# A change to a kernel

A Trainium2 kernel in raw Bass. Each change is traced through the code before it is run; then its result is given, and at the end why.

## The inputs

From the reference program:

~~~python
D_MODEL = 1024
BATCH = 1
SEQ = 256
DEPTH = 2
DEC_BATCH = 8
DEC_SEQ = 1
PAST_LEN = 2048
PAGE_SIZE = 128
GDN_HEADS = 4
GDN_DK = 128
GDN_DV = 128
GDN_CONV = 4
MLA_HEADS = 8
MLA_Q_LORA = 256
MLA_KV_LORA = 128
MLA_NOPE = 64
MLA_ROPE = 32
MLA_VDIM = 64
ROPE_BASE = 10000.0
ATTN_BLOCK = 128
ML_HEADS = 4
ML_DK = 64
ML_DV = 128
CHUNK = 64
D_FF = 2816
FFN_CONV = 3
NORM_EPS = 1e-6
GDN_QK = GDN_HEADS * GDN_DK
GDN_V = GDN_HEADS * GDN_DV
GDN_QKV = 2 * GDN_QK + GDN_V
MLA_QHEAD = MLA_NOPE + MLA_ROPE
MLA_V = MLA_HEADS * MLA_VDIM
MLA_SCALE = MLA_QHEAD ** -0.5
ML_QK = ML_HEADS * ML_DK
ML_V = ML_HEADS * ML_DV
ML_QKV = 2 * ML_QK + ML_V
IN_SIZES = (GDN_QKV, GDN_HEADS, GDN_HEADS, GDN_V, MLA_Q_LORA, MLA_KV_LORA, MLA_ROPE, ML_QKV, ML_HEADS, ML_HEADS, ML_V, 3 * D_MODEL)
IN_WIDTH = sum(IN_SIZES)
kernel_name = 'hybrid_gdn_mla_mlstm_convffn_step'
~~~

The reference program's inputs, by name, type and shape:

~~~text
x_prompt: float32 [1, 256, 1024]
x_sample: float32 [8, 1, 1024]
cache_kv_latent: float32 [2, 160, 128, 128]
cache_k_rope: float32 [2, 160, 128, 32]
state_gdn_conv: float32 [2, 8, 3, 1536]
state_gdn_S: float32 [2, 8, 4, 128, 128]
state_mlstm_C: float32 [2, 8, 4, 64, 128]
state_mlstm_n: float32 [2, 8, 4, 64]
state_mlstm_m: float32 [2, 8, 4]
state_ffn_conv: float32 [2, 8, 2, 2816]
page_table: int32 [8, 16]
norm1_g: float32 [2, 1024]
w_in: float32 [2, 1024, 7088]
gdn_conv_w: float32 [2, 4, 1536]
gdn_A_log: float32 [2, 4]
gdn_dt_bias: float32 [2, 4]
gdn_norm_g: float32 [2, 128]
mla_q_norm_g: float32 [2, 256]
mla_w_uq: float32 [2, 256, 768]
mla_kv_norm_g: float32 [2, 128]
mla_w_uk: float32 [2, 128, 512]
mla_w_uv: float32 [2, 128, 512]
ml_b_i: float32 [2, 4]
ml_b_f: float32 [2, 4]
ml_norm_g: float32 [2, 128]
w_branch_a: float32 [2, 512, 1024]
w_branch_b: float32 [2, 512, 1024]
w_branch_c: float32 [2, 512, 1024]
w_out: float32 [2, 1024, 1024]
norm2_g: float32 [2, 1024]
ffn_w_up: float32 [2, 1024, 5632]
ffn_conv_w: float32 [2, 3, 2816]
ffn_conv_b: float32 [2, 2816]
ffn_w_down: float32 [2, 2816, 1024]
final_norm_g: float32 [1024]
~~~

## The kernel

This version passes the check below. Parts that the changes do not touch are left out, as marked.

~~~python
from contextlib import ExitStack
import numpy as np
import concourse.bass as bass
from concourse import mybir
F32 = mybir.dt.float32
I32 = mybir.dt.int32
U32 = mybir.dt.uint32
ALU = mybir.AluOpType
ACT = mybir.ActivationFunctionType
AX_X = mybir.AxisListType.X
P = 128
D, KT = 1024, 8
L = 2
TP, NB = 256, 8
# ... lines 15 to 18 left out
FFC = 22
# ... lines 20 to 22 left out
NR = 16
# ... lines 24 to 28 left out
SLOTS = 8
N_IN = 33
UNITS = N_IN + 24 + 12 + 8 + 2 * FFC + FFC
C_ID, C_ONE, C_INC, C_LVL = 0, 128, 256, 384
# ... lines 33 to 44 left out
GATE, BRANCH = 2 * N_IN, 2 * N_IN + 6
# ... lines 46 to 59 left out
EARLY = early_products()
PIECES = [e for e in EARLY for _ in e[2]]
LAST_PIECE = [k + 1 == len(PIECES) or PIECES[k + 1] != e for k, e in enumerate(PIECES)]
STREAM = [2, 3, 4, 5, 0, 1, *range(6, 34)] + [h for e in EARLY for h in e[2]] + [h for n in range(8) for h in branch(n, 1)]
STREAM += list(range(GATE + 72, 2 * UNITS))
assert sorted(STREAM) == list(range(2 * UNITS))
ROWS_AT = STREAM.index(0) // 2
assert STREAM[2 * ROWS_AT:2 * ROWS_AT + 2] == [0, 1]
def schedule():
    s, piece = [], [0]
    def add(name, n=1, reader="A", first=0):
        s.extend((name, i, reader) for i in range(first, first + n))
    def half(n):
        for _ in range(n):
            name, i, _, reader = PIECES[piece[0]]
            if LAST_PIECE[piece[0]]:
                s.append((name, i, reader))
            piece[0] += 1
# ... lines 78 to 92 left out
        half(1)
    add("vn0"); half(1); add("s1"); add("o0"); add("ks", 1, "V"); half(1); add("vn1"); half(1); add("o1"); add("s2", 1, "V")
    add("bcM", 4, "V"); half(1); add("bcI", 4, "V"); half(1)
    add("mkT", 2); add("mvT", 2); add("sk", 1, "V"); add("mqk", 2, "V"); add("os", 1, "V"); half(2)
    add("mn0"); add("mc1"); half(2)
    add("out", 4, "V"); half(1); add("na"); add("out", 4, "V", 4); half(1)
    add("mn1"); add("mc2", 1, "V"); half(3)
    s.extend(("bcN", i, "V") for i in (2, 3, 4, 5, 1, 0)); half(2)
    add("mkvT"); add("mvvT", 1, "V"); half(2)
    add("mout", 4, "V"); half(1); add("mq"); add("md"); add("em", 1, "V"); add("mo"); half(3); add("nc", 1, "V"); half(1)
    add("uq", 8, "V"); add("bcK", 4, "V")
    add("uk", 4); add("uv", 2); add("ql")
# ... lines 105 to 135 stand in the diff
        mixed = name == "l2" or mixed and name != "wb"
        for e in ([first_page[name, i]] if (name, i) in first_page else []) + [(name, i)]:
            if e in bank_of:
                continue
            if e[0] == "lsum":
                held.discard(bank_of["ss", e[1]])
            first, n = (0, 8) if not mixed else (6, 2) if name in early else (0, 6)
            turn[n] = (turn[n] + 1) % n
            while first + turn[n] in held:
                turn[n] = (turn[n] + 1) % n
            b = first + turn[n]
            bank_of[e], before[e], user[b] = b, user.get(b), e
            if e[0] == "ss":
                held.add(b)
    return bank_of, before, user
BANK_OF, BEFORE, LAST_USER = turn_banks()
# ... lines 152 to 158 stand in the diff
    page_max=2, powers_turned=2, page_scored=6, ctx_added=2, page_sums=2, par_loaded=16, prow_loaded=64, packed=1, probs=2, probs_raw=2, qk_squares=1, q_nope=8, query_zeros=1,
    l2_root=1, na_root=1, query_blocks=1, row_e=1, row_ea=1,
    row_ln=1, row_m=1, row_m0=1, row_u=1, rows_act=1, rows_dve=1, s_decayed=8, s_loaded=16,
    sample_pads=1, window_zero=1, sconv=1, sconv_tanh=1, silu=13, st_ckv=16, st_conv=16, st_ffn=16,
    st_kr=16, st_m=16, st_pc=32, st_ps=16, st_sc=128, st_sn=32, st_sa=64, st_sb=64, scores_packed=2, solve_clear=1, v_diag=1, z_tanh=4,
)
class Region:
    def __init__(self, arena, at, end):
        self.arena, self.at, self.end = arena, at, end
    def take(self, n, p=P):
        a = self.at
        self.at += n
# ... lines 171 to 175 left out
def build(nc, a):
    with ExitStack() as ctx:
        arena = ctx.enter_context(nc.sbuf_tensor("arena", [P, ARENA], F32))
# ... lines 179 to 184 left out
        ring = fix.take(SLOTS * 1024)
# ... lines 186 to 210 left out
        ident = const[:, C_ID:C_ID + 128]
# ... lines 212 to 239 left out
        to_rows = ident.rearrange("p (h n) -> p h n", h=4)
# ... lines 241 to 297 left out
        ss = r.take3(8, 384)
        lat = [arena[:, ml_at + 2048 * n:ml_at + 2048 * (n + 1)] for n in range(2)] + [r.take(2048) for _ in range(2)]
        paged_at = r.at
        r = Region(arena, s_at + 4096, ARENA)
        ltt = r.take(4096).rearrange("p (t i n) -> p t i n", t=2, i=4)
        ql_at = r.at
        r.take(288)
        ql_pad = arena[:, ql_at:ql_at + 256].rearrange("p (g s m) -> p g s m", g=2, s=4)
# ... lines 306 to 308 left out
        lat += [r.take(2048) for _ in range(4)]
# ... lines 310 to 314 left out
        ppt, cx = (arena[:, rot_at + 512 * i:rot_at + 512 * (i + 1)] for i in range(2))
# ... lines 316 to 327 left out
        w_landed = [sem(f"w_landed{i}") for i in range(SLOTS)]
        runs, landed, total = [], [], [0] * SLOTS
        for u in range(L * UNITS):
            i, j = STREAM[2 * (u % UNITS)], STREAM[2 * (u % UNITS) + 1]
            runs.append([(i, 0, 2)] if u and i % 2 == 0 and j == i + 1 else [(i, 0, 1), (j, 1, 1)])
            total[u % SLOTS] += 16 * len(runs[-1]) if u else 16
            landed.append(total[u % SLOTS])
        w_started, first_half = sem("w_started"), sem("first_half")
        out_ready = sem("out_ready")
        read_by = {"A": sem("read_by_scalar"), "V": sem("read_by_vector")}
# ... lines 338 to 351 left out
        NOUT = len(SCHED)
        def at(l, name, k):
            return signal[name], l * SIGNALS[name] + k
        def up(name, n=1):
            given[name] += n
            return signal[name], n
        def out(l, name, i=0):
            return out_ready, l * NOUT + WHERE[name, i] + 1
        def evac(l, name, i=0):
            reader, k = RANK[name, i]
            return read_by[reader], l * len(READS[reader]) + k + 1
        reads = {"A": 0, "V": 0}
        def read(name, i=0):
            reader, k = RANK[name, i]
            assert reads[reader] == k, (name, i, READS[reader][reads[reader]])
            reads[reader] += 1
            return read_by[reader], 1
        def bank(name, i=0):
# ... lines 370 to 375 stand in the diff
        def heads(ap, n):
            return ap.rearrange("p (h n) -> p h n", n=n)
        OWN = dict(act=400, dve=500, pool=120)
        def stepper(eng, which, l):
            count = [0]
            def link(ins):
                count[0] += 1
                ins.then_inc(own[which], 1)
                eng.wait_ge(own[which], l * OWN[which] + count[0])
            def close():
                assert count[0] < OWN[which]
                eng.sem_inc(own[which], OWN[which] - count[0])
            return link, close
        block = ctx.enter_context(nc.Block())
        @block.sync
        def _(sp):
# ... lines 392 to 397 stand in the diff
                if u == 1:
                    for i in range(2, 4):
# ... lines 400 to 405 stand in the diff
                        load_x(1)
                        continue
                    sp.dma_start(ring[:, slot + 512 * at_:slot + 512 * (at_ + n)],
                                 units[u // UNITS * UNITS + h // 2][:, 512 * (h % 2):512 * (h % 2 + n)]).then_inc(w_landed[u % SLOTS], 16)
            for k, n in ((0, 2), (2, 2), (4, 1)):
                sp.wait_ge(last_norm, k + n)
                sp.dma_start(a["y"][:, TT * k:TT * (k + n)], hn[:, k:k + n, :].rearrange("p k n -> p (k n)")).then_inc(y_out, 16)
            sp.wait_ge(y_out, 80)
        @block.tensor
        def _(pe):
            for l in range(L):
                order, tile = [0], [0]
# ... lines 418 to 429 left out
                def in_order(name, i=0):
                    assert SCHED[order[0]][:2] == (name, i), (SCHED[order[0]], name, i)
                    order[0] += 1
                def claim(name, i=0, *operands):
                    in_order(name, i)
                    return open_bank(name, i, *operands)
                def weights(dst, rhs, k, start=True, stop=True, needs=()):
                    for j in range(k):
                        if j < len(needs) and needs[j]:
                            pe.wait_ge(*needs[j])
                        unit, part = divmod(l * UNITS * 8 + tile[0], 8)
                        slot = unit % SLOTS
# ... lines 442 to 453 left out
                def key_weights(b, rhs, start, stop):
                    for j in range(4):
                        unit, part = divmod(l * UNITS * 8 + tile[0], 8)
                        slot = unit % SLOTS
# ... lines 458 to 473 left out
                piece, early = [0], [None]
                def half(n):
                    for _ in range(n):
                        k = piece[0]
                        name, i, parts, _ = PIECES[k]
                        first = k == 0 or LAST_PIECE[k - 1]
                        if (name, i) == ("wa", 0):
                            pe.wait_ge(*evac(l, "bcN", 5))
                        if (name, i) == ("wc", 0):
                            pe.wait_ge(*evac(l, "bcK", 3))
                        if first:
                            early[0] = open_bank(name, i)
                        rhs = oa if name == "wa" else oc if name == "wc" else hn if first else hn[:, 4:8, :]
                        if (name, i) == ("pa", 1):
                            mm = key_weights(early[0], rhs, first, LAST_PIECE[k])
                        else:
                            mm = weights(early[0][:, 0:TT], rhs, 4, first, LAST_PIECE[k])
                        if LAST_PIECE[k]:
                            in_order(name, i)
                            mm.then_inc(out_ready, 1)
                        piece[0] += 1
                def total(name, k):
                    pe.wait_ge(*at(l, "norm_sum", k))
                    b = claim(name)
                    nc.tensor.matmul(b[:, 0:TT], ones, nsum, start=True, stop=True).then_inc(out_ready, 1)
                project("pq", 0, raw, needs=each("norm_raw", 0))
# ... lines 500 to 511 left out
                project("pq", 2, hn, needs=each("hidden_norm", 0))
# ... lines 513 to 524 left out
                for c_ in range(NCH):
                    for q, row in enumerate((R_G, R_B, R_KD, R_BEG, R_W, R_WK)):
                        mm = nc.tensor.transpose(b[:, (c_ * 6 + q) * 4:(c_ * 6 + q) * 4 + 4],
                                                 rows[0:4, row, c_ * P:(c_ + 1) * P], ident[0:4, 0:4])
                mm.then_inc(out_ready, 1)
                def spread(name, h, row, first=0, last=TT):
                    b = claim(name, h)
                    s = 32 * h
                    nc.tensor.matmul(b[:, 0:last - first], ident[s:s + 4, s + h:s + h + 1].to_broadcast((4, P)),
# ... lines 534 to 540 left out
                for i in range(8):
                    h, r_ = (i + 4) % 4, i < 4
                    mm = nc.tensor.matmul(b[32 * h:32 * h + 32, 0:TT], pick[:, 7 - r_:39 - r_], l2sq[:, h + 4 * r_, :],
# ... lines 544 to 546 left out
                def lengths(i):
                    b = claim("bcL", i)
                    s, r_ = 32 * (i % 4), i // 4
                    nc.tensor.matmul(b[:, 0:TT], ident[s:s + 2, s + r_:s + r_ + 1].to_broadcast((2, P)), l2row[s:s + 2],
# ... lines 551 to 560 left out
                for c_ in range(NCH):
                    b = claim("kT", c_, ("bcL", 7))
                    for h in range(NH):
                        mm = nc.tensor.transpose(b[:, h * P:(h + 1) * P], qkv[:, 4 + h, c_ * P:(c_ + 1) * P], ident)
                    mm.then_inc(out_ready, 1)
                for i in range(8):
                    c_, h = divmod(i, NH)
                    b = claim("aq", i, ("bcB", h), ("bcL", h))
                    nc.tensor.matmul(heads(b[:, 0:256], P), qkv[:, 4 + h, c_ * P:(c_ + 1) * P],
# ... lines 570 to 579 left out
                for c_ in range(NCH):
                    b = claim("vT", c_)
                    for h in range(NH):
                        mm = nc.tensor.transpose(b[:, h * P:(h + 1) * P], qkv[:, 8 + h, c_ * P:(c_ + 1) * P], ident)
# ... lines 584 to 620 left out
                nc.tensor.transpose(b[:, 0:P], kpad.rearrange("p h n -> p (h n)"), ident).then_inc(out_ready, 1)
                b = claim("vvT")
                plain()
                nc.tensor.transpose(b[:, 0:P], vpad.rearrange("p h n -> p (h n)"), ident)
# ... lines 625 to 667 left out
                for c_ in range(NCH):
                    b = claim("mkT", c_, ("pm", 3))
                    for t in range(2):
                        mm = nc.tensor.transpose(b[:, t * P:(t + 1) * P], mk[:, t, c_ * P:(c_ + 1) * P], ident)
                    mm.then_inc(out_ready, 1)
                for c_ in range(NCH):
                    b = claim("mvT", c_, ("pm", 7))
                    for h in range(NH):
                        mm = nc.tensor.transpose(b[:, h * P:(h + 1) * P], mv[:, h, c_ * P:(c_ + 1) * P], ident)
# ... lines 677 to 693 left out
                nc.tensor.matmul(heads(b[:, 0:NS], NB), vnew, vsel, start=True, stop=True).then_inc(out_ready, 1)
# ... lines 695 to 741 left out
                for i in (2, 3, 4, 5, 1, 0):
                    b = claim("bcN", i)
                    s, r_ = (32 * (i - 2), 0) if i >= 2 else (32 * (1 - i), 1)
                    nc.tensor.matmul(b[:, 0:TT], ident[s:s + 2, s + r_:s + r_ + 1].to_broadcast((2, P)), nrow[s:s + 2],
# ... lines 746 to 750 left out
                nc.tensor.transpose(b[0:64, 0:P], kwpad.rearrange("p t n -> p (t n)"), ident)
                nc.tensor.matmul(b[64:128, 0:P], kwpad.rearrange("p t n -> p (t n)"), ident, start=True, stop=True,
# ... lines 753 to 755 left out
                nc.tensor.transpose(b[0:64, 0:P], mvpad.rearrange("p t n -> p (t n)"), ident)
                nc.tensor.matmul(b[64:128, 0:P], mvpad.rearrange("p t n -> p (t n)"), ident, start=True, stop=True,
# ... lines 758 to 787 left out
                nc.tensor.matmul(heads(b[:, 0:NS], NB), mrows, to_rows[:, :, 0:NB], start=True, stop=True).then_inc(out_ready, 1)
# ... lines 789 to 802 left out
                for i in range(4):
                    b = claim("bcK", i)
                    s = 32 * i
                    nc.tensor.matmul(b[:, 0:TT], ident[s:s + 4, s + i:s + i + 1].to_broadcast((4, P)), crow[s:s + 4],
# ... lines 807 to 821 left out
                pe.wait_ge(*at(l, "key_copied", 2))
# ... lines 823 to 832 left out
                def values(g):
                    pe.wait_ge(*at(l, "probs", g + 1))
                    for k in range(3 * g, 3 * g + 3):
                        b = claim("ptT", k)
                        for i in range(4 * k, 4 * k + 4):
                            h, t = divmod(i, 3)
                            mm = nc.tensor.transpose(b[:, (i % 4) * P:(i % 4 + 1) * P], ss[:, h, t * P:(t + 1) * P], ident)
# ... lines 840 to 864 left out
                b = claim("ckB")
                for g in range(2):
                    mm = nc.tensor.matmul(b[0:32, g * P:(g + 1) * P],
                                          ckrep[:, 32 * g:32 * g + 32], ident,
                                          start=True, stop=True)
                mm.then_inc(out_ready, 1)
                def turned_lat(n):
                    return ltt[:, n % 2].rearrange("p i (q t) -> p (i q) t", t=P)
                def pages(n):
                    g, s_ = divmod(n, 4)
                    pe.wait_ge(*at(l, f"lat_in{n}", 32))
                    if s_ == 0:
# ... lines 877 to 894 stand in the diff
                        in_order("ss", g)
                        mm.then_inc(out_ready, 1)
                    else:
                        mm.then_inc(*up("page_scored"))
                def top(g):
                    pe.wait_ge(*at(l, "page_max", g + 1))
                    b = claim("mxT", g)
                    plain()
                    nc.tensor.transpose(b[0:1, 0:P], rmax[:, g:g + 1], ident).then_inc(out_ready, 1)
                    half(1)
                    b = claim("mxB", g, ("mxT", g))
                    nc.tensor.matmul(b[:, 0:1], mrow4, ones[0:1, 0:1],
                                     start=True, stop=True).then_inc(out_ready, 1)
                def turned(g):
# ... lines 909 to 912 left out
                    b = claim("lsum", g)
                    nc.tensor.matmul(b[:, 0:1], same, psum[:, g:g + 1], start=True, stop=True).then_inc(out_ready, 1)
                def context(g):
                    pe.wait_ge(*at(l, "powers_turned", g + 1))
                    b = claim("cx", g)
                    for s_ in range(4):
                        for q in range(4):
                            for i in range(4):
                                r_ = 4 * q + i
                                mm = nc.tensor.matmul(b[32 * i:32 * i + 32, s_ * P:(s_ + 1) * P],
                                                      ppt[:, q * P + 32 * i:q * P + 32 * i + 32],
                                                      lat[4 * g + s_][:, r_ * P:(r_ + 1) * P],
                                                      start=(q == 0), stop=(q == 3), skip_group_check=True)
                    mm.then_inc(out_ready, 1)
                def combine(g):
                    pe.wait_ge(*at(l, "ctx_added", g + 1))
                    b = claim("cmb", g)
                    for s_ in range(4):
                        mm = nc.tensor.matmul(b[:, s_ * 8:(s_ + 1) * 8], cx[:, s_ * P:(s_ + 1) * P], same[:, 8 * s_:8 * s_ + 8],
                                              start=True, stop=True)
                    mm.then_inc(out_ready, 1)
                for n in range(4):
# ... lines 935 to 949 stand in the diff
                turned(1)
                context(1)
                half(3)
                combine(1)
                half(len(PIECES) - piece[0])
                b = claim("ov", 0, ("cmb", 1))
                for h in range(MH):
                    t, s_ = divmod(h, 2)
                    mm = nc.tensor.matmul(b[64 * s_:64 * s_ + 64, t * NB:(t + 1) * NB], wuv[:, h * 64:(h + 1) * 64], ctxs[:, h, :],
                                          start=True, stop=True, skip_group_check=True)
                mm.then_inc(out_ready, 1)
# ... lines 961 to 964 left out
                project("fg", 0, raw, needs=each("norm_raw", 8))
                total("n2", 14)
                project("fu", 0, raw)
                for j in range(1, FFC):
                    project("fg", j, hn, needs=each("hidden_norm", 8) if j == 1 else ())
                    project("fu", j, hn)
                for n in range(8):
                    project("fd", n, hid, FFC, needs=[] if n else [at(l, "hidden", 1)] + [None] * (SB - 1) + [at(l, "hidden", 2)])
                assert order[0] == NOUT and tile[0] == UNITS * 8 and piece[0] == len(PIECES)
# ... lines 974 to 982 left out
            for b in last_rms:
                for i, s in enumerate(tokens[:2]):
                    nc.tensor.matmul(b[:, s], roots[:, i:i + 1].to_broadcast((P, P)), ident, start=True, stop=True, skip_group_check=True)
                nc.tensor.matmul(b[:, TP:TT], roots[96:128, 2:3].to_broadcast((32, P)), ident[96:128, P - NB:P],
                                 start=True, stop=True, skip_group_check=True).then_inc(last_spread, 1)
        @block.scalar
        def _(act):
# ... lines 990 to 1000 left out
            for k in range(KT):
                if k % 2 == 0:
                    act.wait_ge(x_in[k // 2], 16)
                A(qkv[:, k, :], x[:, k, :], ACT.Square).then_inc(*up("norm_square"))
            act.wait_ge(const_in, 16)
            preload()
            for l in range(L):
# ... lines 1008 to 1011 left out
                piece = [0]
                def half(n):
                    for _ in range(n):
                        name, i, _, reader = PIECES[piece[0]]
                        piece[0] += 1
                        if not LAST_PIECE[piece[0] - 1] or reader == "V":
                            continue
                        b = bank(name, i)
                        act.wait_ge(*out(l, name, i))
                        if name == "pm" and i < 2:
                            copy(mq[0:64, 2 * i, :], b[0:64, 0:TT])
                            last = copy(mq[64:128, 2 * i + 1, :], b[64:128, 0:TT])
                        elif name == "pm" and i < 4:
                            last = copy(mk[:, i - 2, :], b[:, 0:TT], 0.125)
                        elif name == "pm" and i < 8:
                            last = copy(mv[:, i - 4, :], b[:, 0:TT])
                        elif name == "pm":
                            last = A(mo[:, i - 8, :], b[:, 0:TT], ACT.Tanh, scale=0.5)
                        elif name == "pa" and i == 0:
                            last = copy(ckv, b[:, 0:TT])
                        elif name == "pa":
                            last = copy(cq[:, i - 2, :], b[:, 0:TT])
                        elif name == "ga":
                            last = A(mg[:, i, :], b[:, 0:TT], ACT.Tanh, scale=0.5)
                        else:
                            if name == "gb":
                                act.wait_ge(*at(l, "branch_c", i + 1))
                            last = A(gx[:, i, :], b[:, 0:TT], ACT.Tanh, scale=0.5)
                        last.then_inc(*read(name, i))
# ... lines 1041 to 1114 left out
                for c_ in range(NCH):
                    even, odd = slice(64 * c_, 64 * c_ + 32), slice(64 * c_ + 32, 64 * c_ + 64)
                    act.wait_ge(*out(l, "Y", 10 + c_))
                    copy(ym[odd, :, 0:32], heads(bank("Y", 10 + c_)[odd, 0:256], 32)).then_inc(*read("Y", 10 + c_))
# ... lines 1119 to 1125 left out
                for c_ in range(NCH):
                    act.wait_ge(*out(l, "Y", 12 + c_))
                    copy(ym[64:128, 4 * c_:4 * c_ + 4, :], heads(bank("Y", 12 + c_)[64:128, 0:256], 64)).then_inc(*read("Y", 12 + c_))
# ... lines 1129 to 1134 left out
                copy(vn, heads(bank("vn0"), P)).then_inc(*read("vn0"))
                half(1)
                act.wait_ge(*out(l, "s1"))
                copy(s1, heads(bank("s1"), P)).then_inc(*read("s1"))
                act.wait_ge(*out(l, "o0"))
                copy(oa[:, :, 0:P], heads(bank("o0"), P)).then_inc(*read("o0"))
                half(1)
                act.wait_ge(*out(l, "vn1"))
                copy(vn, heads(bank("vn1"), P), -1.0).then_inc(*read("vn1"))
                half(1)
                act.wait_ge(*out(l, "o1"))
                copy(oa[:, :, P:TP], heads(bank("o1"), P)).then_inc(*read("o1"))
# ... lines 1147 to 1154 left out
                for c_ in range(NCH):
                    act.wait_ge(*out(l, "mvT", c_))
                    copy(vt[:, 4 * c_:4 * c_ + 4, 0:P], heads(bank("mvT", c_), P)).then_inc(*read("mvT", c_))
# ... lines 1158 to 1161 left out
                copy(oc[:, :, 0:P], heads(bank("mn0"), P)).then_inc(*read("mn0"))
# ... lines 1163 to 1177 left out
                copy(oc[:, :, P:TP], heads(bank("mn1"), P)).then_inc(*read("mn1"))
# ... lines 1179 to 1189 left out
                copy(oc[:, :, TP:TT], heads(bank("mo")[:, 0:NS], NB)).then_inc(*read("mo"))
# ... lines 1191 to 1210 left out
                for g in range(2):
                    last = copy(arena[:, ql_at + P * g:ql_at + P * g + 160].rearrange("p (s m) -> p s m", s=4)[:, :, 0:8],
                                heads(bank("ql")[:, 0:64], 8)[:, :, 4 * g:4 * g + 4].rearrange("p h s -> p s h"))
                last.then_inc(*read("ql"))
                def powers_of(g):
                    act.wait_ge(*at(l, "neg_max", g + 1))
                    for h in range(4 * g, 4 * g + 4):
                        for t, s in enumerate((slice(0, P), slice(P, 3 * P))):
                            last = A(ss[:, h, s], ss[:, h, s], ACT.Exp, scale=SCALE, bias=nmx[:, t, h:h + 1], accum_out=smm[:, t, h:h + 1])
                    last.then_inc(*up("probs_raw"))
                def values(g):
                    for k in range(3 * g, 3 * g + 3):
                        act.wait_ge(*out(l, "ptT", k))
                        copy(ptt[:, 4 * k:4 * k + 4, :], heads(bank("ptT", k), P)).then_inc(*read("ptT", k))
# ... lines 1225 to 1238 left out
                def scored(n):
                    if n % 4 == 3:
                        return out(l, "ss", n // 4)
# ... lines 1242 to 1245 left out
                def pages(n):
                    for i in (0, 2):
                        act.wait_ge(*out(l, "ltr", 4 * n + i))
                        if n >= 2 and i == 0:
                            act.wait_ge(*scored(n - 2))
                        copy(ltt[:, n % 2, i, :], bank("ltr", 4 * n + i)).then_inc(*read("ltr", 4 * n + i))
                    half(1)
                def powers(g):
                    act.wait_ge(*out(l, "ss", g))
                    act.wait_ge(*evac(l, "mxB", g))
                    if g:
                        act.wait_ge(*at(l, "powers_turned", g))
                    A(pnew[:, g:g + 1], snew[:, g:g + 1], ACT.Exp, scale=SCALE, bias=negm[0:32, g:g + 1])
                    A(pp, bank("ss", g), ACT.Exp, scale=SCALE, bias=negm[:, g:g + 1], accum_out=psum[:, g:g + 1]).then_inc(*read("ss", g))
                def context(g):
                    act.wait_ge(*out(l, "cx", g))
                    act.wait_ge(*evac(l, "lsum", g))
                    if g:
                        act.wait_ge(*out(l, "cmb", g - 1))
                    copy(cx, bank("cx", g), rsum[:, g:g + 1]).then_inc(*read("cx", g))
                for n in range(4):
# ... lines 1267 to 1279 stand in the diff
                context(1)
                half(len(PIECES) - piece[0])
                act.wait_ge(*out(l, "ov"))
                copy(ob[:, :, TP:TT], heads(bank("ov")[:, 0:NS], NB)).then_inc(*read("ov"))
                preload()
                act.wait_ge(*out(l, "n2"))
                A(rms, bank("n2")[:, 0:TT], ACT.Sqrt, scale=1.0 / D, bias=EPS).then_inc(*read("n2"))
                act.wait_ge(*at(l, "st_ckv", 16))
                for j in range(FFC):
                    if j:
                        act.wait_ge(*out(l, "fg", j))
                        if j >= 3:
# ... lines 1292 to 1304 left out
                if l + 1 < L:
                    act.wait_ge(*at(l, "hidden", 2))
# ... lines 1307 to 1317 left out
        def _(dve):
            V = nc.vector
            stt, tt_, ts = V.scalar_tensor_tensor, V.tensor_tensor, V.tensor_scalar
            def norm_part(k, square_of, sum_of, first=0):
# ... lines 1322 to 1326 left out
                else:
                    ts(raw[:, k, :], x[:, k, :], par[:, (Q_N2 if first else Q_N1) + k:(Q_N2 if first else Q_N1) + k + 1], None,
                       ALU.mult).then_inc(*up("norm_raw"))
# ... lines 1330 to 1334 left out
            def norm_tile(m, k, first):
                norm_part(k, lambda c: up("norm_square") if c is None else at(m, "norm_square", first + c),
                          lambda c: up("norm_sum") if c is None else at(m, "norm_sum", first // 8 * 7 + c), first)
# ... lines 1338 to 1361 left out
            def add_square(k):
                dve.wait_ge(*at(0, "norm_square", k + 1))
                if k > 1:
                    dve.wait_ge(*at(0, "norm_sum", k - 1))
                tt_(nsum, qkv[:, k, :], qkv[:, 0, :] if k == 1 else nsum, ALU.add).then_inc(*up("norm_sum"))
            for k in range(KT):
                if k % 2 == 0:
                    dve.wait_ge(x_in[k // 2], 16)
                ts(raw[:, k, :], x[:, k, :], par[:, Q_N1 + k:Q_N1 + k + 1], None, ALU.mult).then_inc(*up("norm_raw"))
# ... lines 1371 to 1378 left out
            for i in range(4):
                s = slice(32 * i, 32 * i + 32)
                V.tensor_copy(same[s].rearrange("p (i m) -> p i m", i=4), ident[s, s].unsqueeze(1).to_broadcast((32, 4, 32)))
                last = V.tensor_copy(same_wide[s, P:], ident[s, 32 * i:32 * i + 24])
# ... lines 1383 to 1385 left out
            for l in range(L):
                reads["V"] = 0
                link, close = stepper(dve, "dve", l)
                def normalise(name):
                    dve.wait_ge(*evac(l, name))
                    link(V.reciprocal(rms, rms))
                    for k in range(KT):
                        tt_(hn[:, k, :], raw[:, k, :], rms, ALU.mult).then_inc(*up("hidden_norm"))
                dve.wait_ge(layer_open, l + 1)
                V.memset(ci[:, :, 24:27], 0.0)
                unit_ = l * UNITS + ROWS_AT
                slot_ = unit_ % SLOTS
# ... lines 1398 to 1482 left out
                dve.wait_ge(*at(l, "hist_loaded", 16))
# ... lines 1484 to 1527 left out
                for i in range(8):
                    dve.wait_ge(*out(l, "aq", i))
                    tt_(aq[:, i], heads(bank("aq", i)[:, 0:256], P), dec[:, i:i + 1, :].to_broadcast((P, 2, P)), ALU.mult).then_inc(*read("aq", i))
# ... lines 1531 to 1549 left out
                piece = [0]
                def half(n):
                    for _ in range(n):
                        name, i, _, reader = PIECES[piece[0]]
                        piece[0] += 1
                        if LAST_PIECE[piece[0] - 1] and reader == "V":
                            if name == "pa":
                                early_pa(i)
                            elif name == "wa":
                                early_wa(i)
                            else:
                                early_wc(i)
# ... lines 1562 to 1615 left out
                ts(tm[32:64, :, 0:32], heads(bank("T", 10)[32:64, 0:256], 32), -1.0, None, ALU.mult).then_inc(*read("T", 10))
# ... lines 1617 to 1621 left out
                for c_ in range(NCH):
                    even, odd = slice(64 * c_, 64 * c_ + 32), slice(64 * c_ + 32, 64 * c_ + 64)
                    dve.wait_ge(*out(l, "TT", 10 + c_))
                    ts(tt[even, :, odd], heads(bank("TT", 10 + c_)[even, 0:256], 32), -1.0, None, ALU.mult).then_inc(*read("TT", 10 + c_))
                half(2)
                for c_ in range(NCH):
                    dve.wait_ge(*out(l, "TT", 12 + c_))
                    ts(tt[0:64, 4 * c_:4 * c_ + 4, 64:128], heads(bank("TT", 12 + c_)[0:64, 0:256], 64), -1.0, None, ALU.mult).then_inc(*read("TT", 12 + c_))
# ... lines 1630 to 1676 left out
                for c_ in range(NCH):
                    dve.wait_ge(*out(l, "mqk", c_))
                    tt_(pt[:, 4 * c_:4 * c_ + 4, :], dm[:, 4 * c_:4 * c_ + 4, :], heads(bank("mqk", c_), P), ALU.mult).then_inc(*read("mqk", c_))
# ... lines 1680 to 1682 left out
                V.tensor_copy(oa[:, :, TP:TT], heads(bank("os")[:, 0:NS], NB)).then_inc(*read("os"))
# ... lines 1684 to 1687 left out
                def add_outer(j):
                    dve.wait_ge(*out(l, "out", j))
                    s = slot(j)
                    tt_(S[:, s, :], S[:, s, :], heads(bank("out", j), P), ALU.subtract).then_inc(*read("out", j))
# ... lines 1692 to 1726 left out
                for j in range(4):
# ... lines 1728 to 1730 left out
                    tt_(C[:, s, :], C[:, s, :], heads(bank("mout", j), P), ALU.add).then_inc(*read("mout", j))
# ... lines 1732 to 1769 left out
                def masked(g):
                    for h in range(4 * g, 4 * g + 4):
                        dve.wait_ge(*out(l, "sc", h))
                        tt_(ss[:, h, :], bank("sc", h)[:, 0:384], caus, ALU.add).then_inc(*read("sc", h))
                    dve.wait_ge(*evac(l, "sc", 4 * g + 3))
                    s = slice(4 * g, 4 * g + 4)
                    V.tensor_reduce(mx[:, 0, s], ss[:, s, 0:P], AX_X, ALU.max)
                    link(V.tensor_reduce(mx[:, 1, s], ss[:, s, P:3 * P], AX_X, ALU.max))
                    ts(nmx[:, :, s], mx[:, :, s], -SCALE, None, ALU.mult).then_inc(*up("neg_max"))
                def divided(g):
# ... lines 1780 to 1782 left out
                    tt_(ss[:, s, 0:P], ss[:, s, 0:P], smm[:, 0, s].unsqueeze(2).to_broadcast((P, 4, P)), ALU.mult)
                    tt_(ss[:, s, P:3 * P], ss[:, s, P:3 * P], smm[:, 1, s].unsqueeze(2).to_broadcast((P, 4, 2 * P)), ALU.mult).then_inc(*up("probs"))
# ... lines 1785 to 1804 left out
                V.tensor_copy(snew, bank("sn")[0:32, 0:2]).then_inc(*read("sn"))
                dve.wait_ge(*out(l, "ckB"))
                V.tensor_copy(ckb, heads(bank("ckB")[0:32, 0:2 * P], P)).then_inc(*read("ckB"))
                dve.wait_ge(*at(l, "st_pc", 32))
                dve.wait_ge(*at(l, "st_sn", 32))
                dve.wait_ge(*at(l, "st_conv", 16))
                def scored(n):
                    if n % 4 == 3:
                        return out(l, "ss", n // 4)
                    return at(l, "page_scored", 3 * (n // 4) + n % 4 + 1)
                def pages(n):
                    dve.wait_ge(*at(l, f"lat_in{n}", 32))
# ... lines 1817 to 1825 stand in the diff
                    link(V.tensor_reduce(rmax[:, g:g + 1], bank("ss", g), AX_X, ALU.max))
                    dve.wait_ge(*evac(l, "sn"))
                    tt_(rmax[0:32, g:g + 1], rmax[0:32, g:g + 1], snew[:, g:g + 1], ALU.max).then_inc(*up("page_max"))
                    half(n)
                    dve.wait_ge(*out(l, "mxT", g))
                    link(V.tensor_reduce(mrow, bank("mxT", g)[0:1, 0:P].rearrange("p (i m) -> p m i", i=4), AX_X, ALU.max))
                    V.tensor_copy(mrow4.rearrange("p (i m) -> p i m", i=4), mrow.unsqueeze(1).to_broadcast((1, 4, 32))).then_inc(*read("mxT", g))
                    half(1)
                    dve.wait_ge(*out(l, "mxB", g))
                    ts(negm[:, g:g + 1], bank("mxB", g)[:, 0:1], -SCALE, None, ALU.mult).then_inc(*read("mxB", g))
                    dve.wait_ge(*evac(l, "ss", g))
                    if g:
                        dve.wait_ge(*out(l, "cx", g - 1))
                    V.transpose(ppt, pp).then_inc(*up("powers_turned"))
                    tt_(psum[0:32, g:g + 1], psum[0:32, g:g + 1], pnew[:, g:g + 1], ALU.add).then_inc(*up("page_sums"))
                def total(g):
                    dve.wait_ge(*out(l, "lsum", g))
                    V.reciprocal(rsum[:, g:g + 1], bank("lsum", g)[:, 0:1]).then_inc(*read("lsum", g))
                    dve.wait_ge(*evac(l, "lsum", g))
                    link(tt_(pnr[:, g:g + 1], pnew[:, g:g + 1], rsum[0:32, g:g + 1], ALU.mult))
                def newest(g):
                    dve.wait_ge(*evac(l, "ckB"))
                    dve.wait_ge(*evac(l, "cx", g))
                    c4 = cx[0:32].rearrange("p (s n) -> p s n", s=4)
                    stt(c4, ckb[:, g:g + 1, :].to_broadcast((32, 4, P)), pnr[:, g:g + 1], c4, ALU.mult, ALU.add).then_inc(*up("ctx_added"))
                def combined(g):
                    dve.wait_ge(*out(l, "cmb", g))
                    V.tensor_copy(ctxs[:, :, 4 * g:4 * g + 4], bank("cmb", g)[:, 0:32].rearrange("p (s h) -> p h s", s=4)).then_inc(*read("cmb", g))
# ... lines 1854 to 1868 stand in the diff
                newest(1)
                half(3)
                combined(1)
                half(len(PIECES) - piece[0])
                dve.wait_ge(*out(l, "ov"))
                for n in range(8):
                    dve.wait_ge(*out(l, "wb", n))
                    dve.wait_ge(*evac(l, "gb", n))
                    stt(gx[:, n, :], gx[:, n, :], 1.0, bank("wb", n)[:, 0:TT], ALU.add, ALU.mult).then_inc(*read("wb", n))
                    dve.wait_ge(*evac(l, "wb", n))
                    dve.wait_ge(*at(l, "branch_c", n + 1))
                    tt_(mg[:, n, :], mg[:, n, :], gx[:, n, :], ALU.add).then_inc(*up("merged"))
# ... lines 1881 to 1906 left out
                for j in range(FFC):
# ... lines 1908 to 1931 left out
                    elif j == SB:
                        sample_gate(parts[0], 1)
                        dve.wait_ge(*evac(l, "fu", SB))
                        tt_(hid[:, parts[0], TP:TT], fcs[:, parts[0]], us[:, parts[0]], ALU.mult).then_inc(*up("hidden"))
                dve.wait_ge(*evac(l, "fu", FFC - 1))
                tt_(hid[:, parts[1], TP:TT], fcs[:, parts[1]], us[:, parts[1]], ALU.mult).then_inc(*up("hidden"))
                for n in range(NB):
                    dve.wait_ge(*at(l, f"lat_in{n}", 32))
# ... lines 1940 to 1957 left out
        def _(pool):
# ... lines 1959 to 1961 left out
            dma(idx_raw[:], a["pages"]).then_inc(idx_ready, 16)
# ... lines 1963 to 1974 left out
            def history(l):
                dma(ci[:, :, 0:24], a["conv0"][l].rearrange("p (j n) -> p j n", j=12)).then_inc(*up("hist_loaded", 16))
# ... lines 1977 to 1985 left out
            for l in range(L):
                link, close = stepper(pool, "pool", l)
                pool.wait_ge(*evac(l, "pq", 11))
                pool.wait_ge(*at(l, "hist_loaded", 16))
# ... lines 1990 to 2073 left out
                for s in (64, 96):
                    nc.gpsimd.tensor_copy(kf[s:s + 32, :, 0:TP], kr[64:96, 0:TP].unsqueeze(1).to_broadcast((32, MH, TP))).then_inc(*up("key_copied"))
                    pool.wait_ge(*at(l, "key_copied", 1 + (s == 96)))
                def gather(n):
                    rows_ = bass.IndirectOffsetOnAxis(page_row[:, n:n + 1], 0)
                    nc.gpsimd.indirect_dma_start(lat[n], None, a["lat"], rows_).then_inc(*up(f"lat_in{n}", 16))
                    nc.gpsimd.indirect_dma_start(key[n], None, a["key"], rows_).then_inc(*up(f"lat_in{n}", 16))
# ... lines 2081 to 2094 left out
                for n in range(5, NB):
                    pool.wait_ge(*out(l, "ltr", 4 * (n - 4) + 3))
# ... lines 2097 to 2111 left out
                pool.wait_ge(*at(l, "hidden", 2))
# ... lines 2113 to 2141 left out
    before = [small, qkv, zz]
# ... lines 2143 to 2149 left out
    up = tiles(w_up)
# ... lines 2151 to 2175 left out
def kernel(**inputs):
# ... lines 2177 to 2209 left out
    arrays["lat"] = w["cache_kv_latent"].reshape(L * NPOOL * 8, NR * 128)
    arrays["key"] = w["cache_k_rope"].reshape(L * NPOOL * 8, NR * 32)
    arrays["pages"] = np.repeat(np.ascontiguousarray(w["page_table"].T), 8, axis=0).astype(np.int32)
# ... lines 2213 to 2251 left out
~~~

## The check

Each version is built for the chip and then run in the instruction-level simulator with its race detector on. The run must end, and the outputs must be finite and agree with the reference within bounds. A version can fail by a data race, a semaphore race, a deadlock, NaN or inf, wrong values, a read of memory that it has not written, or a refusal by the build. The simulator fills memory that was never written with NaN and refuses most reads of bytes that still belong to an earlier tile. The race detector takes semaphore waits and drains, with what follows from them, as order. Queue order serves between TensorE's matmuls and transposes, except in the row-tile case below; on another engine it does not order a compute instruction's write after an earlier compute instruction's read, whatever the distance. It also counts as data races, when nothing orders them, two engines on one PSUM bank and 32-partition quadrant, reads included; two matmuls from different row tiles of one tiling mode into one bank and quadrant; and two Pool instructions in which different Q7 cores both read or both write the same 16 partitions, the cores being counted from each operand's start partition. A wait on an engine's compute instruction covers its earlier compute instructions. Most reads of SBUF or PSUM bytes last written under another tensor's name are refused, padding included.

## Change 1, to the kernel above

~~~diff
--- before.py
+++ after.py
@@ -105,31 +105,28 @@
     add("sc", 4, "V"); half(2); add("sc", 4, "V", 4); half(8)
     add("ptT", 3); half(1); add("pv", 2); half(1); add("ptT", 3, "A", 3); half(1); add("pv", 2, "A", 2)
     add("sn", 1, "V"); add("ckB", 1, "V")
-    def pages(n):
+    for n in range(4):
         s.extend(("ltr", 4 * n + i, "AV"[i % 2]) for i in range(4))
         half(1)
-    for n in range(4):
-        pages(n)
-    add("ss"); half(1); add("mxT", 1, "V"); half(1); add("mxB", 1, "V")
-    pages(4); half(1); add("lsum", 1, "V")
-    pages(5); add("cx")
-    pages(6); half(1); add("cmb", 1, "V")
-    pages(7)
-    add("ss", 1, "A", 1); half(2); add("mxT", 1, "V", 1); half(1); add("mxB", 1, "V", 1); half(4); add("lsum", 1, "V", 1); add("cx", 1, "A", 1); half(3); add("cmb", 1, "V", 1); half(len(PIECES) - piece[0])
+    add("ss"); half(1); add("mxT", 1, "V"); half(1); add("mxB", 1, "V"); half(3); add("lsum", 1, "V"); add("cx")
+    at_context = N_IN + piece[0] // 2
+    half(2); add("cmb", 1, "V"); half(11)
+    half(4); add("ss", 1, "A", 1)
+    half(2); add("mxT", 1, "V", 1); half(1); add("mxB", 1, "V", 1); half(4); add("lsum", 1, "V", 1); add("cx", 1, "A", 1); half(3); add("cmb", 1, "V", 1); half(len(PIECES) - piece[0])
     add("ov")
     add("wb", 8, "V"); add("pw", 8, "V")
     add("fg", 1, "V"); add("n2"); add("fu", 1, "V")
     for j in range(1, FFC):
         s += [("fg", j, "A"), ("fu", j, "V")]
     add("fd", 8, "V")
-    return s
-SCHED = schedule()
+    return s, at_context + SLOTS - 1
+SCHED, BLOCKS_AT = schedule()
 WHERE = {(n, i): k for k, (n, i, _) in enumerate(SCHED)}
 READ_AT = {(n, i): WHERE["mxB", i] if n == "ss" else k for (n, i), k in WHERE.items()}
 READS = {r: sorted((e[:2] for e in SCHED if e[2] == r), key=READ_AT.get) for r in "AV"}
 RANK = {e: (r, k) for r in READS for k, e in enumerate(READS[r])}
 def turn_banks():
-    first_page = {("ltr", 0): ("ss", 0), ("ltr", 16): ("ss", 1)}
+    first_page = {("ltr", 0): ("ss", 0), ("cmb", 0): ("ss", 1)}
     early = {e[0] for e in EARLY}
     bank_of, before, user, turn, held, mixed = {}, {}, {}, {8: -1, 6: -1, 2: -1}, set(), False
     for name, i, _ in SCHED:
@@ -152,7 +149,7 @@
 SIGNALS = dict(
     branch_c=8, c_decayed=1, c_loaded=32, conv=12, conv_state=1, conv_tanh=12, decay_exp=1,
     decay_masked=1, diag_set=3, ffn_conv=22, ffn_sconv=2, ffn_stanh=2, ffn_tail=22, ffn_tanh=22, ffn_zeros=1, fh_loaded=16,
-    hidden=2, hidden_norm=16, norm_raw=16, norm_square=16, norm_sum=14, hist_loaded=16, key_copied=2, key_turned=8, **{f"lat_in{n}": 32 for n in range(8)},
+    hidden=2, hidden_norm=16, norm_raw=16, norm_square=16, norm_sum=14, hist_loaded=16, key_copied=2, key_turned=8, lat_turned=16, **{f"lat_blocks{n}": 256 for n in range(4, 8)}, **{f"lat_in{n}": 32 for n in range(8)},
     inverse=1, inverse_turned=1, m_loaded=64, mdecay_exp=1, mdecay_in=4, mdecay_masked=1, merged=8, mla_q=16, mla_kv=16,
     msample_kv=1, mv_diag=1, n_loaded=32, neg_max=2, new_products=1, next_rows=1,
     oa_scaled=1, oa_squares=1, oc_raw=1, oc_root=1, oc_inverse=1, oc_squares=1, ones_column=1, pads_zero=2,
@@ -370,6 +367,9 @@
             return banks[:, BANK_OF[name, i], :]
         roots, totals = cols[:, 0:3], bank("fd", 0)[:, 0:3]
         last_rms = [bank("fd", i)[:, 0:TT] for i in (1, 2)]
+        def quarter_of_latents(n, b, q):
+            return (lat[n - 4][32 * q:32 * q + 32, 512 * b:512 * b + 512].rearrange("i (r j) -> i r j", r=NR),
+                    lat[n][32 * b:32 * b + 32, :].rearrange("i (r q j) -> i r q j", r=NR, q=4)[:, :, q, :])
         def slot(j):
             k = 8 * (j % 4) + 4 * (j // 4)
             return slice(k, k + 4)
@@ -392,6 +392,12 @@
             units = a["weights"]
             def load_x(i):
                 sp.dma_start(x[:, 2 * i:2 * i + 2, :].rearrange("p k n -> p (k n)"), a["x"][:, 2 * TT * i:2 * TT * (i + 1)]).then_inc(x_in[i], 16)
+            def blocks_of_latents(l, n):
+                sp.wait_ge(*out(l, "cx", 0))
+                sp.wait_ge(*at(l, f"lat_in{n}", 32))
+                for b in range(4):
+                    for q in range(4):
+                        sp.dma_start(*quarter_of_latents(n, b, q)).then_inc(*up(f"lat_blocks{n}", 16))
             sp.dma_start(par, a["par"][0]).then_inc(*up("par_loaded", 16))
             for u in range(L * UNITS):
                 slot = (u % SLOTS) * 1024
@@ -400,6 +406,8 @@
                         load_x(i)
                 if u >= SLOTS:
                     sp.wait_ge(w_started, u - SLOTS + 2)
+                if u % UNITS in (BLOCKS_AT, BLOCKS_AT + 1):
+                    blocks_of_latents(u // UNITS, 4 + 2 * (u % UNITS - BLOCKS_AT))
                 for h, at_, n in runs[u]:
                     if u == 0 and at_ == 0:
                         sp.dma_start(ring[:, 0:512], units[h // 2][:, 512 * (h % 2):512 * (h % 2) + 512]).then_inc(first_half, 16)
@@ -877,18 +885,23 @@
                         sb = open_bank("ss", g)
                     else:
                         sb = bank("ss", g)
+                    if n < 4:
+                        for i in range(4):
+                            b = claim("ltr", 4 * n + i)
+                            for q in range(4):
+                                r_ = 4 * i + q
+                                mm = nc.tensor.transpose(b[:, q * P:(q + 1) * P], lat[n][:, r_ * P:(r_ + 1) * P], ident)
+                            mm.then_inc(out_ready, 1)
+                    half(1)
+                    if n < 4:
+                        pe.wait_ge(*evac(l, "ltr", 4 * n + 2))
+                        pe.wait_ge(*evac(l, "ltr", 4 * n + 3))
+                        pe.wait_ge(*at(l, "key_turned", n + 1))
+                    else:
+                        pe.wait_ge(*at(l, "lat_turned", 4 * (n - 3)))
                     for i in range(4):
-                        b = claim("ltr", 4 * n + i)
-                        for q in range(4):
-                            r_ = 4 * i + q
-                            mm = nc.tensor.transpose(b[:, q * P:(q + 1) * P], lat[n][:, r_ * P:(r_ + 1) * P], ident)
-                        mm.then_inc(out_ready, 1)
-                    half(1)
-                    pe.wait_ge(*evac(l, "ltr", 4 * n + 2))
-                    pe.wait_ge(*evac(l, "ltr", 4 * n + 3))
-                    pe.wait_ge(*at(l, "key_turned", n + 1))
-                    for i in range(4):
-                        nc.tensor.matmul(heads(sb[32 * i:32 * i + 32, :], 32), ql_pad[:, g, s_, :], turned_lat(n)[:, :, 32 * i:32 * i + 32],
+                        turned = heads(ltt[:, n % 2, i, :], 32) if n >= 4 else turned_lat(n)[:, :, 32 * i:32 * i + 32]
+                        nc.tensor.matmul(heads(sb[32 * i:32 * i + 32, :], 32), ql_pad[:, g, s_, :], turned,
                                          start=(s_ == 0), stop=False, skip_group_check=True)
                     mm = nc.tensor.matmul(sb, qr_pad[:, g, s_, :], krt[:, n % 2, :], start=False, stop=(s_ == 3), skip_group_check=True)
                     if s_ == 3:
@@ -935,15 +948,14 @@
                     pages(n)
                 half(1)
                 top(0)
-                pages(4)
-                half(1)
+                half(3)
                 turned(0)
-                pages(5)
                 context(0)
-                pages(6)
-                half(1)
+                half(2)
                 combine(0)
-                pages(7)
+                half(11)
+                for n in range(4, NB):
+                    pages(n)
                 half(2)
                 top(1)
                 half(3)
@@ -1267,13 +1279,16 @@
                     pages(n)
                 half(2)
                 powers(0)
-                pages(4)
-                half(1)
-                pages(5)
+                half(3)
                 context(0)
-                pages(6)
-                half(1)
-                pages(7)
+                for n in (5, 7):
+                    act.wait_ge(*at(l, f"lat_in{n}", 32))
+                    for b in range(4):
+                        for q in range(4):
+                            nc.scalar.dma_start(*quarter_of_latents(n, b, q)).then_inc(*up(f"lat_blocks{n}", 16))
+                        half(1)
+                half(5)
+                half(4)
                 half(3)
                 powers(1)
                 half(4)
@@ -1817,9 +1832,14 @@
                     if n >= 2:
                         dve.wait_ge(*scored(n - 2))
                     V.transpose(krt[:, n % 2, :], key[n]).then_inc(*up("key_turned"))
-                    for i in (1, 3):
-                        dve.wait_ge(*out(l, "ltr", 4 * n + i))
-                        V.tensor_copy(ltt[:, n % 2, i, :], bank("ltr", 4 * n + i)).then_inc(*read("ltr", 4 * n + i))
+                    if n < 4:
+                        for i in (1, 3):
+                            dve.wait_ge(*out(l, "ltr", 4 * n + i))
+                            V.tensor_copy(ltt[:, n % 2, i, :], bank("ltr", 4 * n + i)).then_inc(*read("ltr", 4 * n + i))
+                    else:
+                        dve.wait_ge(*at(l, f"lat_blocks{n}", 256))
+                        for i in range(4):
+                            V.transpose(ltt[:, n % 2, i, :], lat[n - 4][:, 512 * i:512 * i + 512]).then_inc(*up("lat_turned"))
                     half(1)
                 def top(g, n):
                     dve.wait_ge(*out(l, "ss", g))
@@ -1854,15 +1874,14 @@
                 for n in range(4):
                     pages(n)
                 top(0, 1)
-                pages(4)
-                half(1)
+                half(3)
                 total(0)
-                pages(5)
                 newest(0)
-                pages(6)
-                half(1)
+                half(2)
                 combined(0)
-                pages(7)
+                half(11)
+                for n in range(4, NB):
+                    pages(n)
                 top(1, 2)
                 half(4)
                 total(1)
~~~

### Trace

1. The hunks in order.
   - `schedule()`: the `ltr` entries 16..31 go. The pages of group 1 move behind `cmb` 0. `at_context = N_IN + piece[0] // 2` is taken after `add("cx")`, and `BLOCKS_AT = at_context + SLOTS - 1`.
   - `turn_banks`: bank of `ss` 1 is chosen at `cmb` 0.
   - `SIGNALS`: `lat_turned=16`, `lat_blocks4..7` at 256 each.
   - `quarter_of_latents`: lat[n-4] written from lat[n], SBUF to SBUF.
   - Sync: `blocks_of_latents` for n = 4 at unit BLOCKS_AT and n = 6 at the next.
   - Tensor: pages 4..7 have no `ltr`, and wait on `lat_turned`.
   - Scalar: DMAs for n = 5, 7, and new half counts.
   - Vector: four 32x32-block transposes per page n >= 4.

2. Half counts after `cx` 0. Schedule: 2, `cmb`, 11, 4, `ss` 1. Tensor: `half(2)`, `combine(0)`, `half(11)`, then one half in each of pages 4..7, with `in_order("ss", 1)` at the end of page 7: 2+11+4. Scalar: 4 halves for n = 5 and 4 for n = 7, then 5 and 4, which is 17, the same as 2+11+4. Vector: 2, 11, 4. Before `cx` 0 there are three halves between `mxB` and `lsum` in tensor; vector and scalar also have `half(3)`. The counts agree, so the order asserts hold here.

3. Are the blocks laid out right? The destination partition 32q+i, column 512b+32r+j receives lat[n][32b+i, 128r+32q+j]. Both sides are [32, 16, 32], and only dim 0 steps partitions. `V.transpose` swaps within 32x32 blocks, so partition 32q+j, column 32r+i of `ltt[:, n % 2, b, :]` holds that value. `heads(ltt[...], 32)` presents (r, i), the same as the former `turned_lat(n)[:, :, 32 * i:32 * i + 32]` with i as b. The values agree.

4. Does overwriting lat[0..3] collide with their last readers? They are read by the transposes of pages 0..3 and by `context(0)`. Sync waits `out(l, "cx", 0)`. Scalar waits it in its own `context(0)` before the DMAs. Both also wait `lat_in{n}` 32 for the source. `context(1)` reads lat[4..7], which are only read by the copies. Vector waits 256 = 16 DMAs x 16, the full sum, so no partial completion passes. Each of the four semaphores is fed by one queue.

5. `ltt` reuse: vector waits `scored(n - 2)` before page n. For n = 4 that is `page_scored` 3, for n = 5 it is `ss` 0, for n = 6 it is page 4's own score. Tensor waits `lat_turned` 4, 8, 12, 16. The dropped wait on `key_turned` is covered: in vector's order, the `krt` transpose precedes the four `lat_turned` increments, and a wait on a later compute instruction covers the engine's earlier compute instructions. Pool's remaining waits name `ltr` up to 4*3+3 = 15, still produced.

6. Bank of `ss` 1: it is held from its turn until `lsum` 1. It is opened by tensor after `combine(0)`, and the early pieces in between use the other pair of banks. The predecessor's evacuation is earlier work. No new cycle over this bank appears in the printed lines.

7. Where does the sync engine place the page-4 copies? It handles units in `u` order and, for u >= 8, runs `sp.wait_ge(w_started, u - SLOTS + 2)` before it tests BLOCKS_AT. So the question is which unit tensor is on at `cx` 0. Write p for `piece[0]` at that point. The code takes it as N_IN + p//2 = 33 + p//2.

8. Test against `STREAM`. It begins `[2, 3, 4, 5, 0, 1, *range(6, 34)]`, which is 34 halves, and then come the halves of EARLY. Ring units follow this list: `i, j = STREAM[2 * (u % UNITS)], ...`. Piece k is thus half 34+k, in unit 17 + k//2, not 33 + k//2. The sizes confirm it: halves 34..65 of the input weights are EARLY pieces too, as `pa` and `pm` occur in `half`. PIECES counts them, and p counts from zero. The estimate is therefore 16 units too high.

9. Follow it with numbers, p even for simplicity. BLOCKS_AT = 40 + p/2. To reach the DMAs there, sync must pass `w_started >= 34 + p/2` in layer 0, which by the ring's reuse rule means that tensor has begun unit 33 + p/2. Tensor, after `cx` 0, runs 2 + 11 halves and the one half in `pages(4)`: pieces up to p+13, whose last unit is 17 + (p+13)//2 = 23 + p/2. It has then started about 24 + p/2 units. The missing distance is ten units.

10. Can tensor go on without the copies? `pages(4)` reaches `pe.wait_ge(*at(l, "lat_turned", 4))`. Those increments come from vector's page 4 after `dve.wait_ge(*at(l, "lat_blocks4", 256))`. The only issuer for n = 4 is `blocks_of_latents(u // UNITS, 4 + ...)` on sync; scalar's loop is `for n in (5, 7)`. Tensor's later weights come only after the blocked wait. With 24 + p/2 units started, sync can pass u up to 30 + p/2, and stands at 31 + p/2, before 40 + p/2. The cycle is closed: sync waits on tensor, tensor on vector, vector on sync.

11. Could the unseen lines 442 to 453 count `w_started` differently? They hold tensor's start signal and are not printed. Any count safe for the ring cannot free the slot of unit 32 + p/2 while tensor stays in unit 23 + p/2, since each slot serves units eight apart. An odd p shifts the figures by one at most. The 34 halves before EARLY are fixed by the printed list, and `assert ... tile[0] == UNITS * 8` ties tensor's tiles to the stream.

12. Does anything fail earlier? BLOCKS_AT is below UNITS = 143, so no assertion speaks to it. Five more semaphores are claimed; the full list is partly left out, so that total is not formed. The DMA shapes and the SBUF transposes are legal by their printed patterns. The races examined are closed. The certain fault on every schedule is the cycle in layer 0 at page 4. The forecast is a deadlock: sync never issues the `lat_blocks4` copies because `at_context` takes N_IN where the pieces begin at unit 17.

Verdict before the run: it deadlocks (chance of passing: 5 in 100).

### Result

The version deadlocked.

~~~text
DeadlockException: Deadlock detected!
simulate(): machine quiescent with 29 timeline(s) still parked — deadlock:
  Core 0: PE waits for DVE, DVE waits for SP, SP waits for PE.
  Core 0: PE is stuck at I-2198 (Matmult, kernel.py:904): lat_turned (Sem166) is 0 and must be >= 4. DVE I-7784 (StreamTranspose, kernel.py:1842) would add 1, but DVE is stuck at it; 31 more instructions would add to it.
  Core 0: DVE is st
~~~

## Trying a fix

Steps 8 to 10 found this: PE, at kernel.py:904, needs `lat_turned` 4 and reads 0; DVE, stuck at kernel.py:1842, waits for SP; SP waits for PE. `at_context` starts at `N_IN` instead of piece 0's unit, 17. The printed message is cut at DVE's wait.

~~~diff
--- before.py
+++ after.py
@@ -110,5 +110,5 @@
         half(1)
     add("ss"); half(1); add("mxT", 1, "V"); half(1); add("mxB", 1, "V"); half(3); add("lsum", 1, "V"); add("cx")
-    at_context = N_IN + piece[0] // 2
+    at_context = (STREAM.index(EARLY[0][2][0]) + piece[0]) // 2
     half(2); add("cmb", 1, "V"); half(11)
     half(4); add("ss", 1, "A", 1)
~~~

With U = 17 + p//2, `BLOCKS_AT` is U + 7, so sync needs `w_started` U + 1 for page 4 and U + 2 for page 6. The 13 halves after `cx` 0 and the one in `pages(4)` start both units before the `lat_turned` wait. Sync's other waits are met by then. The new risk is what the deadlock hid: a race on `lat[0]` to `lat[3]` against left-out lines, or wrong block values. Chance of passing: 80 in 100.

The patched version passed the check.

The run confirms the shifted placement. It shows no race on `lat[0]` to `lat[3]` in the simulator; a chip did not run it. The patch cures the cycle with no wait added, and gives up no part of the change. No other printed line makes the slip. "Sync's other waits are met by then" was partly a guess: the line that issues the gather of `lat_in4` is left out, as is tensor's `w_started` increment.

## Why change 1 failed

The rule is in the code: an increment that an engine waits for must not sit behind a wait that only its own later progress can meet. Sync issues in program order, so the placed copies inherit `sp.wait_ge(w_started, u - SLOTS + 2)`. Before the change, scalar and vector filled `ltt` from the `ltr` banks, with no sync copy between. A chip would hang too (not run): the page "Debugging Trainium Hangs" of the Trainium skill names unsatisfiable semaphore waits as a cause.

The trace in hindsight. The forecast was right. Step 8 decided it, by counting 34 halves before EARLY against `N_IN` = 33 units; steps 9 and 10 closed the cycle, and these deciding steps hold. Step 8's view of what EARLY holds and steps 9 and 11's count of `w_started` rest on left-out lines; the result makes them likely. The patched version differs only in `at_context`, so its pass supports steps 2 to 6 for the simulator only.

To carry over. When a dependent DMA is slotted into a prefetch loop by a computed index, recompute that index from the stream list and check that the consumer can reach the start count the loop waits for before it needs the DMA.
